# A change to a kernel

A Trainium2 kernel in raw Bass. Each change is traced through the code before it is run; then its result is given, and at the end why.

## The inputs

From the reference program:

~~~python
D_MODEL = 1024
BATCH = 1
SEQ = 2048
DEPTH = 2
N_META = 16
N_MIXERS = 2
N_CONV_LAYERS = (DEPTH + 1) // 2
N_GLA_LAYERS = DEPTH // 2
DN_ALPHA = (2 * DEPTH) ** 0.25
DN_BETA = (8 * DEPTH) ** -0.25
LN_EPS = 1e-5
RMS_EPS = 1e-6
CONV_CH = D_MODEL
CONV_TAPS = 31
CONV_IN = 3 * CONV_CH
GLA_HEADS = 4
GLA_DK = D_MODEL // 2
GLA_DV = D_MODEL
GLA_HK = GLA_DK // GLA_HEADS
GLA_HV = GLA_DV // GLA_HEADS
GLA_GATE_RANK = 16
GLA_TAU = 16.0
GLA_CHUNK = 64
GLA_IN = 2 * GLA_DK + 2 * GLA_DV + GLA_GATE_RANK
DEPTH_2 = 1
D_MIX = D_MODEL
D_ATTN = D_MIX // 2
D_POOL = D_MIX - D_ATTN
HEAD_DIM = 64
N_Q_HEADS = D_ATTN // HEAD_DIM
N_KV_HEADS = 2
Q_PER_KV = N_Q_HEADS // N_KV_HEADS
D_KV = N_KV_HEADS * HEAD_DIM
WINDOW = 128
BLOCK = 128
N_BUCKETS = 32
MAX_DISTANCE = 128
POOL_WINDOWS = (2, 4, 8, 16)
N_POOL_GROUPS = len(POOL_WINDOWS)
POOL_GROUP = D_POOL // N_POOL_GROUPS
D_IN = 2 * D_ATTN + 2 * D_KV + 2 * D_POOL
EPS = 1e-6
NEG = -1e30
_drawn_inputs = setup_inputs
def setup_inputs(seed=0):
    out = dict(first_inputs(seed))
    for name, value in second_inputs(seed + 1).items():
        if name != "x":
            out[name + "_2"] = value
    return out
def setup_inputs(seed=0):
    import zlib
    import numpy as np
    out = dict(_drawn_inputs(seed))
    spreads = {}
    factors = {'conv_b_in': 8.0,
     'conv_b_dw': 8.0,
     'conv_norm_g': 8.0,
     'conv_norm_b': 8.0,
     'conv_b_out': 2.975,
     'gla_b_a': 8.0,
     'gla_norm_g': 8.0,
     'attn_sink_2': 8.0}
    for name, (base, spread) in spreads.items():
        noise = np.random.default_rng([zlib.crc32(name.encode()), seed]).standard_normal(out[name].shape)
        drawn = base * np.exp(spread * noise) if base else spread * noise
        out[name] = __import__('jax').numpy.asarray(drawn.astype(out[name].dtype))
    for name, factor in factors.items():
        out[name] = (out[name] * factor).astype(out[name].dtype)
    return out
~~~

## The kernel

This version passes the check below. Parts that the changes do not touch are left out, as marked.

~~~python
from contextlib import ExitStack
import numpy as np
import concourse.bass as bass
from concourse import mybir
F32 = mybir.dt.float32
F16 = mybir.dt.float16
ACT = mybir.ActivationFunctionType
ALU = mybir.AluOpType
P = 128
D = 1024
KT = D // P
SEQ = 2048
META = 16
L = META + SEQ
# ... lines 15 to 20 left out
WS = 256.0
# ... lines 22 to 24 left out
PRM_TAP, PRM_BDW, PRM_BA, PRM_BG, PRM_BZ, PRM_NG, PRM_NB = 0, 31, 32, 33, 34, 35, 36
NPRM = 37
class Mem:
# ... lines 28 to 34 left out
    def sb(self, name, shape, dt=F32):
        return self.ctx.enter_context(self.nc.sbuf_tensor(f"{self.stage}_{name}", shape, dt))
    def ps(self, name, shape, dt=F32):
        return self.ctx.enter_context(self.nc.psum_tensor(f"{self.stage}_{name}", shape, dt))
    def sem(self, name):
        self.sems.append(self.nc.alloc_semaphore(name=f"{self.stage}_{name}"))
        return self.sems[-1]
class Ahead:
    def __init__(self, nc):
        self.nc, self.sem, self.count = nc, nc.alloc_semaphore(name="loaded_ahead"), 0
    def load(self, sp, dst, src):
        sp.dma_start(dst, src).then_inc(self.sem, 16)
        self.count += 16
def w_out_room(H):
    return H[:, :, :].rearrange("p k n -> p (k n)").bitcast(F32)[:, 0:KT * D].rearrange("p (k n) -> p k n", k=KT)
def w_out_rows(w_out):
    return w_out.rearrange("(k p) n -> p k n", p=P)
def three_pass(nc, out, w_hi, w_lo, x_hi, x_lo, first, last):
    nc.tensor.matmul(out, w_hi, x_hi, start=first, stop=False)
    nc.tensor.matmul(out, w_hi, x_lo, start=False, stop=False)
    return nc.tensor.matmul(out, w_lo, x_hi, start=False, stop=last)
def conv_mix(nc, ahead, next_w, xT, conv_w, conv_prm, gate_z, H_hi, H_lo, C):
    with ExitStack() as ctx:
# ... lines 58 to 81 left out
        s_ws, s_wh = m.sem("w_scaled"), m.sem("w_hi_done")
# ... lines 83 to 112 left out
        def c_tile(j):
            return C[:, j * L + META:(j + 1) * L]
        def ring_before(j):
            return j * (RING + 1)
        with nc.Block() as block:
            @block.sync
            def _(sp):
# ... lines 120 to 132 left out
                for j in range(KT + LAG):
                    if j < KT:
                        for i in (3 * j + 2, 3 * j + 3, 3 * j + 4):
                            if i < 3 * KT:
                                load_w(i)
                    if j >= LAG:
                        for t in range(NTT):
# ... lines 140 to 146 stand in the diff
            def _(act):
                nc.scalar.preload_act_table_set("silu_and_others")
                def split_w(j, s):
                    i = 3 * j + s
                    act.wait_ge(s_w[i % 2], 16 * (i // 2 + 1))
                    old = j - (3 if s == Z else 2)
                    if old >= 0:
                        act.wait_ge(s_mm[s], (old + 1) * NTT)
                    nc.scalar.activation(ws[:, i % 2, :], ws[:, i % 2, :], ACT.Copy, scale=WS).then_inc(s_ws, 1)
                    act.wait_ge(s_ws, i + 1)
                    nc.scalar.activation(rows(weights(0, j, s)), ws[:, i % 2, :], ACT.Copy).then_inc(s_wh, 1)
                def split_x(t):
                    act.wait_ge(s_x[t], 16)
                    nc.scalar.activation(H_hi[:, :, TO[t]:TO[t] + TW[t]], xs[:, :, TO[t]:TO[t] + TW[t]],
                                         ACT.Copy).then_inc(s_xh, 1)
                def gate(j, t):
# ... lines 163 to 166 left out
                    nc.scalar.activation(sig[:, i % 2, 0:w], bank(j, t, G), ACT.Tanh, scale=0.5 / WS,
                                         bias=col(j, PRM_BG)).then_inc(s_th, 1)
                    act.wait_ge(s_th, i + 1)
                    nc.scalar.activation(sig[:, i % 2, 0:w], sig[:, i % 2, 0:w], ACT.Copy, scale=0.5, bias=0.5).then_inc(s_sig, 1)
                def silu_z(j, t):
# ... lines 172 to 175 left out
                    nc.scalar.activation(sz[:, t % 2, 0:TW[t]], bank(j, t, Z), ACT.Silu, scale=1.0 / WS,
                                         bias=col(j, PRM_BZ)).then_inc(s_sz, 1)
                def start_sum(j):
# ... lines 179 to 181 left out
                    nc.scalar.activation(acc[:, :], window(j, TAPS - 1), ACT.Identity, scale=col(j, TAPS - 1),
                                         bias=col(j, PRM_BDW)).then_inc(s_init, 1)
                def start_c(j):
                    if j == 0:
                        act.wait_ge(s_xl, NTT)
                    nc.scalar.activation(c_tile(j), window(j, 0), ACT.Copy, scale=col(j, 0)).then_inc(s_base, 1)
                def product(j, i):
# ... lines 189 to 191 left out
                    nc.scalar.activation(prod[:, r % 2, :], window(j, i), ACT.Copy, scale=col(j, i)).then_inc(s_ring, 1)
                def read_sum(j):
# ... lines 194 to 196 left out
                    nc.scalar.activation(prod[:, r % 2, :], acc[:, :], ACT.Copy).then_inc(s_ring, 1)
                split_w(0, G)
# ... lines 199 to 201 left out
                nc.scalar.activation(pv[:, :, 0:TAPS], pv[:, :, 0:TAPS], ACT.Copy, scale=1.0 / WS).then_inc(s_ps, 1)
                nc.scalar.activation(pv[:, :, PRM_BA:PRM_BA + 1], pv[:, :, PRM_BA:PRM_BA + 1], ACT.Copy,
                                     scale=WS).then_inc(s_ps, 1)
                nc.scalar.activation(pv[:, :, PRM_BG:PRM_BG + 1], pv[:, :, PRM_BG:PRM_BG + 1], ACT.Copy,
                                     scale=0.5).then_inc(s_ps, 1)
                split_w(0, A)
                act.wait_ge(s_ps, 3)
                for j in range(KT + LAG):
# ... lines 210 to 214 left out
                    for t in range(NTT):
                        if j == 0 and t + 1 < NTT:
                            split_x(t + 1)
                        if j < KT:
                            gate(j, t)
                            if t == 0:
                                split_w(j, Z)
                            elif t in (1, 2) and j + 1 < KT:
                                split_w(j + 1, t - 1)
# ... lines 224 to 229 left out
            def _(pool):
# ... lines 231 to 233 left out
                def add(j, i):
# ... lines 235 to 240 left out
                    nc.gpsimd.tensor_tensor(c_tile(j), c_tile(j), prod[:, r % 2, :], ALU.add).then_inc(s_add, 1)
                def split_w(j, s):
                    i = 3 * j + s
                    pool.wait_ge(s_wh, i + 1)
                    nc.gpsimd.tensor_tensor(rows(weights(1, j, s)), ws[:, i % 2, :], rows(weights(0, j, s)),
                                            ALU.subtract).then_inc(s_wlp, 1)
                for j in range(KT + 1):
# ... lines 248 to 251 left out
                    for i in range(RING):
                        if i == 2 and 1 <= j < KT:
                            split_w(j, Z)
                        if i in (4, 6) and j + 1 < KT:
                            split_w(j + 1, (i - 4) // 2)
# ... lines 257 to 259 left out
            def _(pe):
                for n, (j, t, s) in enumerate(sections):
# ... lines 262 to 269 left out
                    for k in range(KT):
                        mm = three_pass(nc, bank(j, t, s), hi[:, k, :], lo[:, k, :], H_hi[:, k, TO[t]:TO[t] + TW[t]],
# ... lines 272 to 274 left out
            def _(dve):
                def split_w(j, s):
                    i = 3 * j + s
                    dve.wait_ge(s_wh, i + 1)
                    nc.vector.tensor_tensor(rows(weights(1, j, s)), ws[:, i % 2, :], rows(weights(0, j, s)),
                                            ALU.subtract).then_inc(s_wl, 1)
                def split_x(t):
                    dve.wait_ge(s_xh, t + 1)
                    nc.vector.scalar_tensor_tensor(out=H_lo[:, :, TO[t]:TO[t] + TW[t]], in0=xs[:, :, TO[t]:TO[t] + TW[t]], scalar=1.0,
                                                   in1=H_hi[:, :, TO[t]:TO[t] + TW[t]], op0=ALU.mult,
                                                   op1=ALU.subtract).then_inc(s_xl, 1)
# ... lines 286 to 307 left out
                def first_tokens():
                    dve.wait_ge(s_first, KT)
                    dve.wait_ge(s_wlp, 3 * KT - 3)
                    half = KT // 2
# ... lines 312 to 314 left out
                    for h in range(2):
# ... lines 316 to 322 left out
                        nc.vector.tensor_reduce(fsum[:, h * half:(h + 1) * half, :], room, mybir.AxisListType.X, ALU.add).then_inc(s_fs, 1)
                    dve.wait_ge(s_fs, 2)
                    bias = bass.AP(w.tensor, w.offset + PRM_BDW, [list(w.ap[0]), [NPRM, KT], [0, META]])
                    nc.vector.tensor_tensor(xs[:, :, 0:META], fsum[:, :, :], bias, ALU.add).then_inc(s_fs, 1)
# ... lines 327 to 347 left out
                nc.vector.tensor_tensor(c_tile(KT - 1), c_tile(KT - 1), acc[:, :], ALU.add).then_inc(s_end, 1)
class Row:
    def __init__(self, T, u):
        self.T, self.u = T, u
# ... lines 352 to 354 left out
        self.half = 2 * T + (u + 1) // 2
# ... lines 356 to 366 left out
GROUP = 4 * P
# ... lines 368 to 385 left out
def group_f32(M, k, T, start=None):
# ... lines 387 to 389 left out
def group_split(M, k, T, first=0, n=None, start=None):
# ... lines 391 to 400 left out
def out_layer(nc, ahead, next_loads, stage, rows_in, vecs, rows_out, M, H_hi, H_lo, conv=None, pre_g=None,
              gain=None):
    g_dram, b_dram, bias_dram = vecs
    with ExitStack() as ctx:
        m = Mem(nc, ctx, stage)
        w_hi = m.sb("w_hi", [P, KT, D], F16)
        w_lo = m.sb("w_lo", [P, KT, D], F16)
        w_in = w_out_room(H_hi)
        loaded = ahead.count
# ... lines 410 to 419 left out
        eps = m.sb("eps", [P, 3])
        po = [[m.ps(f"out{b}{h}", [P, 512]) for h in range(2)] for b in range(2)]
# ... lines 422 to 424 left out
        s_wh, s_wl = m.sem("w_hi_done"), m.sem("w_lo_done")
# ... lines 426 to 449 left out
        if conv is not None:
# ... lines 451 to 453 left out
            ones = m.sb("ones_over_d", [P, P])
# ... lines 455 to 457 left out
            p_mu, p_e2 = m.ps("mean", [P, GROUP]), m.ps("mean_of_squares", [P, GROUP])
            c_sq, c_e2 = m.sem("c_squared"), m.sem("c_sums_added")
            c_msq, c_var, c_sd, c_rs = m.sem("c_mean_sq"), m.sem("c_var"), m.sem("c_std"), m.sem("c_rstd")
            c_d, c_n, c_sl, c_m = m.sem("c_centred"), m.sem("c_normed"), m.sem("c_silu"), m.sem("c_gated")
# ... lines 462 to 480 left out
        with nc.Block() as block:
# ... lines 482 to 522 left out
            def _(pool):
# ... lines 524 to 527 left out
                for c, e in enumerate((LN_EPS / ALPHA ** 2, RMS_EPS, LN_EPS)):
                    nc.gpsimd.memset(eps[:, c:c + 1], e).then_inc(s_const, 1)
                if conv is not None:
                    nc.gpsimd.memset(ones[:, :], 1.0 / D).then_inc(s_const, 1)
# ... lines 532 to 546 left out
            def _(act):
                if bias_bc is not None:
                    act.wait_ge(s_vec, 16 * NVEC)
                    nc.scalar.activation(bias_bc[:, :], bias_bc[:, :], ACT.Copy, scale=1.0 / ALPHA).then_inc(s_bias, 1)
                if gain is not None:
                    act.wait_ge(s_gl, 16)
                    nc.scalar.activation(gs[:, :], gs[:, :], ACT.Copy, scale=WS).then_inc(s_gs, 1)
                    act.wait_ge(s_gs, 1)
                act.wait_ge(ahead.sem, loaded)
                for k in range(KT):
                    nc.scalar.activation(w_hi[:, k, :], w_in[:, k, :], ACT.Copy if gain is None else ACT.Identity,
                                         scale=WS if gain is None else gs[:, k % 2:k % 2 + 1]).then_inc(s_wh, 1)
                act.wait_ge(s_const, NCONST)
                scratch = act.alloc_register(f"{stage}_act_scratch")
                def squares(T):
                    w = group_cols(T)[1]
                    for k in range(KT):
# ... lines 564 to 568 left out
                        nc.scalar.activation(sl[:, k % 2, 0:w], group_f32(M, k, T, c0), ACT.Square).then_inc(c_sq, 1)
                def stats(T):
                    w = group_cols(T)[1]
                    act.wait_ge(c_e2, (T + 1) * KT + KT)
                    if not is_meta(T):
                        act.wait_ge(c_n, (T + 1) * KT)
                    nc.scalar.activation(rstd[:, 0:w], p_mu[:, 0:w], ACT.Square).then_inc(c_msq, 1)
                    act.wait_ge(c_var, T + 2)
                    nc.scalar.activation(rstd[:, 0:w], rstd[:, 0:w], ACT.Sqrt, bias=eps[:, 2:3]).then_inc(c_sd, 1)
                def tiles(T, ks):
                    w = group_cols(T)[1]
                    for k in ks:
                        n = (T + 1) * KT + k
                        act.wait_ge(c_n, n + 1)
# ... lines 583 to 587 left out
                        nc.scalar.activation(sl[:, k % 2, 0:w], group_f32(M, k, T, c0), ACT.Silu, scale=prm[:, 2 * k:2 * k + 1],
                                             bias=prm[:, 2 * k + 1:2 * k + 2]).then_inc(c_sl, 1)
                    for k in ks:
# ... lines 591 to 593 left out
                        nc.scalar.activation(group_split(M, k, T, start=c0)[0], sl[:, k % 2, 0:w], ACT.Copy).then_inc(c_hi, 1)
# ... lines 595 to 600 left out
                def step(row):
# ... lines 602 to 604 left out
                    if row.ok():
                        n, b = row.n, row.r % 2
                        act.wait_ge(s_mv, row.s + 1)
                        nc.scalar.activation(sd[0:n, b, 0:1], mv[0:n, b, 1:2], ACT.Sqrt, bias=eps[0:n, 0:1]).then_inc(s_sd, 1)
                    old = row.plus(-LT)
                    if old.ok():
                        for h in range(2):
                            act.wait_ge(s_tr, old.s * 2 + (h + 1))
                            first = fresh(act, scratch, old.first)
                            nc.scalar.activation(row_cols(H_hi, old, h, first), pt[h][:, :].rearrange("p (k n) -> p k n", k=4)[:, :, 0:old.n],
                                                 ACT.Copy).then_inc(s_th, 1)
                    if row.ok():
                        act.wait_ge(s_nm, row.s + 1)
                        nc.scalar.activation(t[0:n, row.r], t[0:n, row.r], ACT.Identity, scale=sd[0:n, b, 1:2],
                                             bias=sd[0:n, b, 2:3]).then_inc(s_u, 1)
                    if pre_g is not None:
                        o = row.plus(-2)
                        if o.ok():
# ... lines 623 to 627 left out
                            nc.scalar.activation(hn[0:n, b], t[0:n, o.r], ACT.Square, accum_out=s2[0:n, b, 0:1]).then_inc(s_sq, 1)
                            act.wait_ge(s_sq, o.s + 1)
                            nc.scalar.activation(s2[0:n, b, 1:2], s2[0:n, b, 0:1], ACT.Sqrt, scale=1.0 / D,
                                                 bias=eps[0:n, 1:2]).then_inc(s_sd2, 1)
# ... lines 632 to 634 left out
            def _(pe):
                def stats(T):
                    w = group_cols(T)[1]
                    for k in range(KT):
                        pe.wait_ge(s_const, NCONST)
                        if k == 0 and not is_meta(T):
                            pe.wait_ge(c_d, (T + 1) * KT)
# ... lines 642 to 645 left out
                def step(row):
                    if row.fixed and row.s == -1:
                        conv_part(stats, lambda T, ks: None, row)
                    if row.ok():
# ... lines 650 to 654 left out
                        for h in range(2):
                            for k in range(KT):
                                x_hi, x_lo = group_split(M, k, row.T, P * row.u if row.n == P else 0, n)
                                cols = slice(h * 512, h * 512 + 512)
                                if row.fixed and row.s == 0 and h == 0:
                                    pe.wait_ge(s_wl, k + 1)
                                mm = three_pass(nc, po[b][h][0:n, :], x_hi, x_lo, w_hi[:, k, cols], w_lo[:, k, cols],
                                                k == 0, k == KT - 1)
                        mm.then_inc(s_mm, 1)
                        conv_part(stats, lambda T, ks: None, row)
# ... lines 665 to 679 left out
            def _(dve):
                for k in range(KT):
                    dve.wait_ge(s_wh, k + 1)
                    nc.vector.scalar_tensor_tensor(out=w_lo[:, k, :], in0=w_in[:, k, :],
                                                   scalar=WS if gain is None else gs[:, k % 2:k % 2 + 1], in1=w_hi[:, k, :],
                                                   op0=ALU.mult, op1=ALU.subtract).then_inc(s_wl, 1)
                def stats(T):
                    w = group_cols(T)[1]
                    dve.wait_ge(c_e2, (T + 2) * KT)
                    dve.wait_ge(c_msq, T + 2)
                    nc.vector.tensor_tensor(rstd[:, 0:w], p_e2[:, 0:w], rstd[:, 0:w], ALU.subtract).then_inc(c_var, 1)
                    dve.wait_ge(c_sd, T + 2)
                    nc.vector.reciprocal(rstd[:, 0:w], rstd[:, 0:w]).then_inc(c_rs, 1)
                def tiles(T, ks):
                    w = group_cols(T)[1]
                    for k in ks:
                        c, n = group_f32(M, k, T), (T + 1) * KT + k
                        nc.vector.tensor_tensor(c, c, p_mu[:, 0:w], ALU.subtract).then_inc(c_d, 1)
                    for k in ks:
                        c, n = group_f32(M, k, T), (T + 1) * KT + k
                        dve.wait_ge(c_rs, T + 2)
                        dve.wait_ge(c_d, n + 1)
                        nc.vector.tensor_tensor(c, c, rstd[:, 0:w], ALU.mult).then_inc(c_n, 1)
                    for k in ks:
# ... lines 704 to 708 left out
                    for k in ks:
# ... lines 710 to 712 left out
                        nc.vector.tensor_tensor(lo, sl[:, k % 2, 0:w], hi, ALU.subtract).then_inc(c_lo, 1)
                def tiles2(T, ks):
                    for i in range(0, len(ks), 2):
                        tiles(T, ks[i:i + 2])
                def step(row):
                    if row.ok():
# ... lines 719 to 724 left out
                        for h in range(2):
                            xh = x[:, h * 512:h * 512 + 512]
                            nc.vector.scalar_tensor_tensor(out=xh, in0=po[b][h][0:n, :], scalar=1.0 / (WS * ALPHA), in1=xh,
# ... lines 728 to 739 left out
                    if row.ok():
# ... lines 741 to 744 left out
                        nc.vector.reciprocal(sd[0:n, b, 1:2], sd[0:n, b, 0:1]).then_inc(s_rs, 1)
# ... lines 746 to 748 left out
                    if pre_g is not None:
                        o = row.plus(-3)
                        if o.ok():
                            q = o.r % 2
                            dve.wait_ge(s_sd2, o.s + 1)
                            nc.vector.reciprocal(s2[0:o.n, q, 2:3], s2[0:o.n, q, 1:2]).then_inc(s_rs2, 1)
# ... lines 755 to 758 left out
                    if old.ok():
                        for h in range(2):
                            dve.wait_ge(s_th, 2 * old.s + (h + 1))
                            nc.vector.tensor_tensor(row_cols(H_lo, old, h),
                                                    pt[h][:, :].rearrange("p (k n) -> p k n", k=4)[:, :, 0:old.n],
                                                    row_cols(H_hi, old, h), ALU.subtract).then_inc(s_tl, 1)
                    conv_part(stats, tiles2, row)
                row_loop(dve, step, LT, ROUNDS)
def conv_out(nc, ahead, next_loads, rows_in, vecs, rows_out, norm_prm, gate_z, M, H_hi, H_lo):
    g_dram, b_dram, bias_dram = vecs
    with ExitStack() as ctx:
        m = Mem(nc, ctx, "co")
        R = 3
        GROUPS = ((0, META + 2 * P), (META + 2 * P, 2 * P)) + tuple((META + g * GROUP, GROUP) for g in range(1, SEQ // GROUP))
        GROUP_OF = (0,) * 3 + (1,) * 2 + (2,) * 4 + (3,) * 4 + (4,) * 4
        STATS = {0: 2, 3: 3, 7: 4}
        NORMS = {0: (1, range(KT)), 1: (2, range(4)), 2: (2, range(4, 8)), 4: (3, range(4)), 5: (3, range(4, 8)),
                 8: (4, range(4)), 9: (4, range(4, 8))}
        UNITS = {0: (1, range(KT))}
        UNITS.update({4 * T + u - 7: (T, range(2 * u, 2 * u + 2)) for T in (2, 3, 4) for u in range(4)})
# ... lines 779 to 785 stand in the diff
        mv = m.sb("mean_var", [P, 2, 2])
        sd = m.sb("std", [P, 2, 3])
        eps = m.sb("eps", [P, 2])
        ident = m.sb("ident", [P, P])
        ones = m.sb("ones_over_d", [P, P])
        prm = m.sb("norm_prm", [P, 2 * KT])
        sq = m.sb("c_squares", [P, 2, GROUP])
        sl = m.sb("silu", [P, R, GROUP])
        sz = m.sb("silu_z", [P, R, GROUP])
        po = [[m.ps(f"out{b}{h}", [P, 512]) for h in range(2)] for b in range(2)]
# ... lines 796 to 801 stand in the diff
        s_in = [m.sem(f"rows_loaded{q}") for q in range(4)]
        s_st = [m.sem(f"h_stored{q}") for q in range(4)]
        s_xb, s_mm, s_t, s_bn, s_mv = (m.sem("bias_added"), m.sem("out_psum"), m.sem("residual_sum"), m.sem("bn_stats_done"),
                                       m.sem("mean_var_done"))
# ... lines 806 to 810 left out
        c_msq, c_var, c_sd, c_rs = m.sem("c_mean_sq"), m.sem("c_var"), m.sem("c_std"), m.sem("c_rstd")
        c_d, c_n, c_sl, c_m = m.sem("c_centred"), m.sem("c_normed"), m.sem("c_silu"), m.sem("c_gated")
# ... lines 813 to 822 left out
        def c_tile(T, k):
            return M[:, k * L + GROUPS[T][0]:k * L + sum(GROUPS[T])]
        def c_half(T, k, lo, first=0, n=None):
            c0, w = GROUPS[T]
            first += 2 * (k * L + c0) + lo * w
            return M16[:, first:first + (w if n is None else n)]
        def units(eng, s):
            T, ks = UNITS.get(s, (0, ()))
            for k in ks:
# ... lines 832 to 834 left out
                eng.wait_ge(s_lh, 2)
            else:
                eng.wait_ge(s_h, s + 1)
        with nc.Block() as block:
# ... lines 839 to 844 stand in the diff
                    sp.dma_start(tile(s), dram_rows(rows_in, s)).then_inc(s_in[s % 4], 16)
                def load_gate(T, k):
                    n, (c0, w) = T * KT + k, GROUPS[T]
                    if n >= R:
# ... lines 849 to 853 left out
                def vector(buf, v, sem):
                    sp.dma_start(buf[:, :], bass.AP(v.tensor, v.offset, [[0, P], [1, D]])).then_inc(sem, 16)
# ... lines 856 to 865 left out
                for s in range(NS + 1):
# ... lines 867 to 873 left out
                    if s == LAST - 2:
                        sp.wait_ge(s_mm, 2 * (LAST - 3))
                        for dst, src in next_loads:
                            ahead.load(sp, dst, src)
# ... lines 878 to 881 left out
            def _(pool):
                nc.gpsimd.memset(ones[:, :], 1.0 / D).then_inc(s_ones, 1)
# ... lines 884 to 892 left out
                def gate(T, k):
                    n, w = T * KT + k, GROUPS[T][1]
# ... lines 895 to 897 left out
                def low(T, k):
                    n, w = T * KT + k, GROUPS[T][1]
                    pool.wait_ge(c_hi, n + 1)
                    nc.gpsimd.tensor_tensor(c_half(T, k, 1), sl[:, n % R, 0:w], c_half(T, k, 0), ALU.subtract).then_inc(c_lo, 1)
                def gated(T, ks):
                    for i, k in enumerate(ks):
                        gate(T, k)
                        if i:
                            low(T, ks[i - 1])
                    if len(ks):
                        low(T, ks[-1])
# ... lines 909 to 921 left out
                    if s + 1 < NS:
                        add_bias(s + 1)
            @block.scalar
            def _(act):
# ... lines 926 to 942 stand in the diff
                    if n == 0:
                        act.wait_ge(s_prm, 16)
                    if n >= R:
                        act.wait_ge(c_lo, n - R + 1)
                    nc.scalar.activation(sl[:, n % R, 0:w], c_tile(T, k), ACT.Silu, scale=prm[:, 2 * k:2 * k + 1],
                                         bias=prm[:, 2 * k + 1:2 * k + 2]).then_inc(c_sl, 1)
                def high(T, k):
                    n, w = T * KT + k, GROUPS[T][1]
                    act.wait_ge(c_m, n + 1)
                    nc.scalar.activation(c_half(T, k, 0), sl[:, n % R, 0:w], ACT.Copy).then_inc(c_hi, 1)
                def gated(T, ks, beside=None):
                    for i, k in enumerate(ks):
                        if i == 0:
                            silu(T, k)
                        if i + 1 < len(ks):
                            silu(T, ks[i + 1])
# ... lines 959 to 983 stand in the diff
                            act.wait_ge(s_tr, 2 * (s - 2) + h + 1)
                            nc.scalar.activation(H_hi[:, 4 * h:4 * h + 4, first:first + n],
                                                 pt[h][:, :].rearrange("p (k n) -> p k n", k=4)[:, :, 0:n], ACT.Copy).then_inc(s_th, 1)
                    if s < NS:
                        n, b = n_of(s), s % 2
                        act.wait_ge(s_mv, s + 1)
                        nc.scalar.activation(sd[0:n, b, 0:1], mv[0:n, b, 1:2], ACT.Sqrt, bias=eps[0:n, 0:1]).then_inc(s_sd, 1)
                        act.wait_ge(s_nm, s + 1)
# ... lines 992 to 1012 stand in the diff
                    for h in range(2):
                        if s == LAST:
                            pe.wait_ge(s_lh, h + 1)
                        elif h == 0:
# ... lines 1017 to 1022 left out
                            mm = nc.tensor.transpose(pt[h][:, q * P:q * P + n], tile(s)[:, c:c + P], ident[0:n, 0:n])
                        mm.then_inc(s_tr, 1)
                stats(0)
                stats(1)
                for s in range(NS + 2):
# ... lines 1028 to 1033 stand in the diff
                            for k in range(KT):
                                if s == 0:
                                    pe.wait_ge(s_wl, h * KT + k + 1)
                                at = first_of(s) - GROUPS[T][0]
                                c = slice(h * 512, h * 512 + 512)
                                mm = three_pass(nc, po[s % 2][h][0:n, :], c_half(T, k, 0, at, n), c_half(T, k, 1, at, n),
                                                w_hi[:, k, c], w_lo[:, k, c], k == 0, k == KT - 1)
                            mm.then_inc(s_mm, 1)
                    if s == 2:
                        pe.wait_ge(s_id, 2)
                    if s >= 2:
                        transposes(s - 2)
                    if s in STATS:
# ... lines 1047 to 1081 stand in the diff
                        normed(*NORMS[s])
                    if s < NS:
                        n, b, x = n_of(s), s % 2, tile(s)
                        dve.wait_ge(s_xb, s + 1)
                        for h in range(2):
                            xh = x[:, h * 512:h * 512 + 512]
                            dve.wait_ge(s_mm, 2 * s + h + 1)
                            nc.vector.scalar_tensor_tensor(out=xh, in0=po[b][h][0:n, :], scalar=1.0 / (WS * ALPHA), in1=xh,
# ... lines 1090 to 1096 left out
                        nc.vector.reciprocal(sd[0:n, b, 1:2], sd[0:n, b, 0:1]).then_inc(s_rs, 1)
# ... lines 1098 to 1100 left out
                    if s == LAST:
                        for h in range(2):
                            c = slice(h * 512, h * 512 + 512)
# ... lines 1104 to 1108 left out
                    if s >= 2:
                        n, first = n_of(s - 2), first_of(s - 2)
                        for h in range(2):
                            dve.wait_ge(s_th, 2 * (s - 2) + h + 1)
                            nc.vector.tensor_tensor(H_lo[:, 4 * h:4 * h + 4, first:first + n],
                                                    pt[h][:, :].rearrange("p (k n) -> p k n", k=4)[:, :, 0:n],
                                                    H_hi[:, 4 * h:4 * h + 4, first:first + n], ALU.subtract).then_inc(s_tl, 1)
                    if s in STATS:
                        finish(STATS[s])
GH = 4
DK = D // 2 // GH
DV = D // GH
# ... lines 1121 to 1145 left out
def gla_mix(nc, ahead, next_w, w_heads, w_gate, M, H_hi, H_lo):
    with ExitStack() as ctx:
# ... lines 1148 to 1175 left out
        zero, one, eps = cst[:, 0:1], cst[:, 1:2], cst[:, 2:3]
        loaded = ahead.count
# ... lines 1178 to 1183 left out
        s_wh, s_wl, s_wg = m.sem("w_hi_done"), m.sem("w_lo_done"), m.sem("gate_w_loaded")
# ... lines 1185 to 1252 left out
        with nc.Block() as block:
# ... lines 1254 to 1318 left out
            def _(act):
                nc.scalar.preload_act_table_set("natural_log_exp_and_others")
                act.wait_ge(ahead.sem, loaded)
                for h in range(2):
                    nc.scalar.activation(wa[0][:, 4 * h:4 * h + 4, :].rearrange("p k n -> p (k n)"), gla_slot(M, h), ACT.Copy,
                                         scale=WS).then_inc(s_wh, 1)
                def split(hd, qs):
                    for q in qs:
# ... lines 1327 to 1335 left out
                        nc.scalar.activation(piece(q)[0], staged(hd, q), ACT.Copy, scale=WS).then_inc(s_wh, 1)
                split(0, range(PIECES))
                act.wait_ge(s_c, NCONST + 2)
                for c in range(NG):
                    act.wait_ge(s_a1p, c + 1)
                    if c == 0:
                        nc.scalar.activation(a1m[:, :], p_lg[0:32, 0:META], ACT.Copy, scale=1.0 / WS).then_inc(s_a1, 1)
                    else:
                        r = slice(32 * (c - 1), 32 * c)
                        nc.scalar.activation(a1[r, :], (p_k, p_q)[c % 2][r, :], ACT.Copy, scale=1.0 / WS).then_inc(s_a1, 1)
# ... lines 1346 to 1643 left out
BAND = 3 * P
NBLK = SEQ // P
HEADS = 2 * QT
PITCH = 4 * P
WCOLS = KT * 2 * P
# ... lines 1649 to 1661 left out
def attn_first_loads(M, w_kv, w_tiles):
    half = [slice(h * (WCOLS // 2), (h + 1) * (WCOLS // 2)) for h in range(2)]
    return [(attn_slot(M, 2 * i + h), w[:, half[h]]) for i, w in enumerate((w_kv, w_tiles[0])) for h in range(2)]
def attn_mix(nc, ahead, next_w, w_tiles, onehot, rel_bias, sink, copies, M, H_hi, H_lo):
    with ExitStack() as ctx:
        m = Mem(nc, ctx, "at")
        wst = m.sb("w_stage", [P, 2, WCOLS // 2])
        w = [m.sb("w_hi", [P, 2, KT, P], F16), m.sb("w_lo", [P, 2, KT, P], F16)]
        kT = m.sb("kT", [P, SEQ])
        v = m.sb("v", [P, NBLK, P])
        bias = m.sb("bias", [P, HEADS * BAND])
# ... lines 1673 to 1686 left out
        loaded = ahead.count
# ... lines 1688 to 1693 left out
        s_wh, s_wl = m.sem("w_hi_done"), m.sem("w_lo_done")
# ... lines 1695 to 1719 left out
        with nc.Block() as block:
            @block.sync
            def _(sp):
# ... lines 1723 to 1725 left out
                def load(p):
                    for h in range(2):
                        sp.wait_ge(s_wl, 2 * p + (h + 1))
                        cols = slice(h * (WCOLS // 2), (h + 1) * (WCOLS // 2))
                        src = w_tiles[p, :, cols] if isinstance(p, int) else \
                            w_tiles[bass.ds(p, 1), :, cols].rearrange("a p n -> (a p) n")
                        sp.dma_start(wst[:, h, :], src).then_inc(s_w[h], 16)
# ... lines 1733 to 1835 left out
            def _(pe):
# ... lines 1837 to 1905 left out
                def tile(p, last):
                    for n in range(NBLK):
                        U, g, u, T = p * NBLK + n, p * 4 + n // 4, n % 4, n // 4
                        scores(U, g, n)
                        ks = range(4 * (u % 2), 4 * (u % 2) + 4)
# ... lines 1911 to 2024 left out
def pool_mix(nc, ahead, next_w, w_pool_in, pool_w, pool_scale, edges, M, H_hi, H_lo):
# ... lines 2026 to 2029 left out
    with ExitStack() as ctx:
        m = Mem(nc, ctx, "pl")
        wst = m.sb("w_stage", [P, 2, WCOLS // 2])
        w = [m.sb("w_hi", [P, 2, KT, 2 * P], F16), m.sb("w_lo", [P, 2, KT, 2 * P], F16)]
# ... lines 2034 to 2045 left out
        s_wh, s_wl = m.sem("w_hi_done"), m.sem("w_lo_done")
# ... lines 2047 to 2052 left out
        loaded = ahead.count
# ... lines 2054 to 2210 left out
def final_layer(nc, ahead, post_g, rows_in, rows_out, M, H_hi):
    with ExitStack() as ctx:
        m = Mem(nc, ctx, "fo")
        w_hi, w_lo = m.sb("w_hi", [P, KT, D], F16), m.sb("w_lo", [P, KT, D], F16)
        w_in = w_out_room(H_hi)
        loaded = ahead.count
# ... lines 2217 to 2220 left out
        eps = m.sb("eps", [P, 1])
        po = [[m.ps(f"out{b}{h}", [P, 512]) for h in range(2)] for b in range(2)]
        s_wh, s_wl = m.sem("w_hi_done"), m.sem("w_lo_done")
# ... lines 2224 to 2319 left out
def program(nc, xT, x_rows, conv_w, conv_prm, norm_prm, conv_w_out, conv_b_out, ln_g, ln_b, gla_w, gla_w_a, gla_w_gate,
# ... lines 2321 to 2326 left out
    with ExitStack() as ctx:
        H_hi = ctx.enter_context(nc.sbuf_tensor("H_hi", [P, KT, L], F16))
        H_lo = ctx.enter_context(nc.sbuf_tensor("H_lo", [P, KT, L], F16))
        M = ctx.enter_context(nc.sbuf_tensor("mixed", [P, KT * L], F32))
        ahead = Ahead(nc)
# ... lines 2332 to 2398 left out
~~~

## The check

Each version is built for the chip and then run in the instruction-level simulator with its race detector on. The run must end, and the outputs must be finite and agree with the reference within bounds. A version can fail by a data race, a semaphore race, a deadlock, NaN or inf, wrong values, a read of memory that it has not written, or a refusal by the build. The simulator fills memory that was never written with NaN and refuses most reads of bytes that still belong to an earlier tile. The race detector takes semaphore waits and drains, with what follows from them, as order. Queue order serves between TensorE's matmuls and transposes, except in the row-tile case below; on another engine it does not order a compute instruction's write after an earlier compute instruction's read, whatever the distance. It also counts as data races, when nothing orders them, two engines on one PSUM bank and 32-partition quadrant, reads included; two matmuls from different row tiles of one tiling mode into one bank and quadrant; and two Pool instructions in which different Q7 cores both read or both write the same 16 partitions, the cores being counted from each operand's start partition. A wait on an engine's compute instruction covers its earlier compute instructions. Most reads of SBUF or PSUM bytes last written under another tensor's name are refused, padding included.

## Change 1, to the kernel above

~~~diff
--- before.py
+++ after.py
@@ -140,7 +140,9 @@
                             sp.wait_ge(s_sz, (j - LAG) * NTT + t + 1)
                             sp.dma_start(gate_z[j - LAG][:, TO[t]:TO[t] + TW[t]], sz[:, t % 2, 0:TW[t]]).then_inc(s_szo[t % 2], 16)
                 sp.wait_ge(s_mm[Z], KT * NTT)
-                ahead.load(sp, w_out_room(H_hi), w_out_rows(next_w))
+                for h in range(2):
+                    c = slice(h * 512, h * 512 + 512)
+                    ahead.load(sp, w_out_room(H_hi)[:, :, c], w_out_rows(next_w)[:, :, c])
                 sp.wait_ge(s_szo[0], 16 * 3 * KT)
                 sp.wait_ge(s_szo[1], 16 * 2 * KT)
             @block.scalar
@@ -779,7 +781,7 @@
         w_hi = m.sb("w_hi", [P, KT, D], F16)
         w_lo = m.sb("w_lo", [P, KT, D], F16)
         w_in = w_out_room(H_hi)
-        loaded = ahead.count
+        loaded = [ahead.count - 16, ahead.count]
         t = m.sb("rows", [P, 4, D])
         g_bc, b_bc, bias_bc = m.sb("g_bc", [P, D]), m.sb("b_bc", [P, D]), m.sb("bias_bc", [P, D])
         st = m.sb("bn_stats", [P, 2, 12])
@@ -796,6 +798,13 @@
         pt = [m.ps(f"tr{h}", [P, 512]) for h in range(2)]
         p_mu, p_e2 = m.ps("mean", [P, GROUP]), m.ps("mean_of_squares", [P, GROUP])
         M16 = M.bitcast(F16)
+        def mean(T):
+            return (po[1][0] if T == 1 else p_mu)[:, 0:GROUPS[T][1]]
+        def spread_of(T):
+            return (po[1][1] if T == 1 else p_e2)[:, 0:GROUPS[T][1]]
+        def mean_sq(T):
+            w = GROUPS[T][1]
+            return t[:, 3, T * 512:T * 512 + w] if T < 2 else sq[:, 0, 0:w]
         s_wh, s_wl = m.sem("w_hi_done"), m.sem("w_lo_done")
         s_vec, s_bv, s_prm = m.sem("vectors_loaded"), m.sem("bias_loaded"), m.sem("prm_loaded")
         s_ones, s_id, s_eps, s_bias = m.sem("ones_set"), m.sem("ident_set"), m.sem("eps_set"), m.sem("bias_scaled")
@@ -839,6 +848,8 @@
             @block.sync
             def _(sp):
                 def load_row(s):
+                    if s == 3:
+                        sp.wait_ge(c_var, 2)
                     if s >= 4:
                         sp.wait_ge(s_st[s % 4], 16 * (s // 4))
                         sp.wait_ge(s_tr, 2 * (s - 4) + 2)
@@ -926,17 +937,16 @@
                 nc.scalar.preload_act_table_set("sqrt_and_others")
                 act.wait_ge(s_eps, 2)
                 def square(T, k):
-                    if T >= 1 and k == 0:
+                    if T >= 3 and k == 0:
                         act.wait_ge(c_var, T)
-                    elif T >= 1 or k >= 2:
+                    if T >= 1 or k >= 2:
                         act.wait_ge(c_e2, T * KT + k - 1)
                     nc.scalar.activation(sq[:, k % 2, 0:GROUPS[T][1]], c_tile(T, k), ACT.Square).then_inc(c_sq, 1)
                 def mean_square(T):
-                    w = GROUPS[T][1]
                     act.wait_ge(c_e2, T * KT + KT)
-                    nc.scalar.activation(sq[:, 0, 0:w], p_mu[:, 0:w], ACT.Square).then_inc(c_msq, 1)
+                    nc.scalar.activation(mean_sq(T), mean(T), ACT.Square).then_inc(c_msq, 1)
                     act.wait_ge(c_var, T + 1)
-                    nc.scalar.activation(p_e2[:, 0:w], p_e2[:, 0:w], ACT.Sqrt, bias=eps[:, 1:2]).then_inc(c_sd, 1)
+                    nc.scalar.activation(spread_of(T), spread_of(T), ACT.Sqrt, bias=eps[:, 1:2]).then_inc(c_sd, 1)
                 def silu(T, k):
                     n, w = T * KT + k, GROUPS[T][1]
                     act.wait_ge(c_n, n + 1)
@@ -959,25 +969,23 @@
                         high(T, k)
                         if beside:
                             beside(k)
-                def split_w(h):
-                    for k in range(KT):
-                        c = slice(h * 512, h * 512 + 512)
-                        nc.scalar.activation(w_hi[:, k, c], w_in[:, k, c], ACT.Copy, scale=WS).then_inc(s_wh, 1)
                 def next_squares(k):
-                    for i in ((2 * k - 8, 2 * k - 7) if k >= 4 else ()):
-                        square(1, i)
+                    if k + 2 < KT:
+                        square(1, k + 2)
                 for k in range(KT):
                     square(0, k)
-                act.wait_ge(ahead.sem, loaded)
-                split_w(0)
+                square(1, 0)
+                square(1, 1)
                 mean_square(0)
                 act.wait_ge(s_bv, 16)
                 nc.scalar.activation(bias_bc[:, :], bias_bc[:, :], ACT.Copy, scale=1.0 / ALPHA).then_inc(s_bias, 1)
                 gated(0, range(KT), next_squares)
-                split_w(1)
                 mean_square(1)
                 for s in range(NS + 2):
                     gated(*UNITS.get(s, (0, ())))
+                    if s in STATS:
+                        square(STATS[s], 0)
+                        square(STATS[s], 1)
                     if s >= 2:
                         n, first = n_of(s - 2), first_of(s - 2)
                         for h in range(2):
@@ -992,21 +1000,22 @@
                         nc.scalar.activation(tile(s), tile(s), ACT.Identity, scale=sd[0:n, b, 1:2],
                                              bias=sd[0:n, b, 2:3]).then_inc(s_u, 1)
                     if s in STATS:
-                        for k in range(KT):
+                        for k in range(2, KT):
                             square(STATS[s], k)
                         mean_square(STATS[s])
             @block.tensor
             def _(pe):
                 def stats(T):
                     w = GROUPS[T][1]
-                    if T:
+                    if T >= 2:
                         pe.wait_ge(c_n, T * KT)
-                    else:
+                    elif T == 0:
                         pe.wait_ge(s_ones, 1)
                     for k in range(KT):
-                        nc.tensor.matmul(p_mu[:, 0:w], ones[:, :], c_tile(T, k), start=(k == 0), stop=(k == KT - 1))
+                        nc.tensor.matmul(mean(T), ones[:, :], c_tile(T, k), start=(k == 0), stop=(k == KT - 1))
+                    for k in range(KT):
                         pe.wait_ge(c_sq, T * KT + k + 1)
-                        nc.tensor.matmul(p_e2[:, 0:w], ones[:, :], sq[:, k % 2, 0:w], start=(k == 0),
+                        nc.tensor.matmul(spread_of(T), ones[:, :], sq[:, k % 2, 0:w], start=(k == 0),
                                          stop=(k == KT - 1)).then_inc(c_e2, 1)
                 def transposes(s):
                     n = n_of(s)
@@ -1028,6 +1037,8 @@
                     if s < NS:
                         T, n = GROUP_OF[s], n_of(s)
                         pe.wait_ge(c_lo, (T + 1) * KT)
+                        if s == 1:
+                            pe.wait_ge(c_n, 2 * KT)
                         for h in range(2):
                             if s >= 2:
                                 pe.wait_ge(s_t, 2 * (s - 2) + h + 1)
@@ -1047,35 +1058,37 @@
                         stats(STATS[s])
             @block.vector
             def _(dve):
-                def split_w(h):
-                    for k in range(KT):
-                        c = slice(h * 512, h * 512 + 512)
+                def split_w(h, ks):
+                    c = slice(h * 512, h * 512 + 512)
+                    dve.wait_ge(ahead.sem, loaded[h])
+                    for k in ks:
+                        nc.vector.tensor_scalar(w_hi[:, k, c], w_in[:, k, c], WS, None, ALU.mult).then_inc(s_wh, 1)
+                    for k in ks:
                         dve.wait_ge(s_wh, h * KT + k + 1)
                         nc.vector.scalar_tensor_tensor(out=w_lo[:, k, c], in0=w_in[:, k, c], scalar=WS, in1=w_hi[:, k, c],
                                                        op0=ALU.mult, op1=ALU.subtract).then_inc(s_wl, 1)
                 def finish(T):
-                    w = GROUPS[T][1]
                     dve.wait_ge(c_msq, T + 1)
-                    nc.vector.tensor_tensor(p_e2[:, 0:w], p_e2[:, 0:w], sq[:, 0, 0:w], ALU.subtract).then_inc(c_var, 1)
+                    nc.vector.tensor_tensor(spread_of(T), spread_of(T), mean_sq(T), ALU.subtract).then_inc(c_var, 1)
                     dve.wait_ge(c_sd, T + 1)
-                    nc.vector.reciprocal(p_e2[:, 0:w], p_e2[:, 0:w]).then_inc(c_rs, 1)
+                    nc.vector.reciprocal(spread_of(T), spread_of(T)).then_inc(c_rs, 1)
                 def normed(T, ks):
-                    w = GROUPS[T][1]
                     def scaled(k):
                         dve.wait_ge(c_d, T * KT + k + 1)
-                        nc.vector.tensor_tensor(c_tile(T, k), c_tile(T, k), p_e2[:, 0:w], ALU.mult).then_inc(c_n, 1)
+                        nc.vector.tensor_tensor(c_tile(T, k), c_tile(T, k), spread_of(T), ALU.mult).then_inc(c_n, 1)
                     dve.wait_ge(c_rs, T + 1)
                     for i, k in enumerate(ks):
-                        nc.vector.tensor_tensor(c_tile(T, k), c_tile(T, k), p_mu[:, 0:w], ALU.subtract).then_inc(c_d, 1)
+                        nc.vector.tensor_tensor(c_tile(T, k), c_tile(T, k), mean(T), ALU.subtract).then_inc(c_d, 1)
                         if i:
                             scaled(ks[i - 1])
                     scaled(ks[-1])
                 for i, e in enumerate((LN_EPS / ALPHA ** 2, LN_EPS)):
                     nc.vector.memset(eps[:, i:i + 1], e).then_inc(s_eps, 1)
-                split_w(0)
+                split_w(0, range(KT // 2))
                 finish(0)
                 normed(0, range(KT))
-                split_w(1)
+                split_w(0, range(KT // 2, KT))
+                split_w(1, range(KT))
                 finish(1)
                 for s in range(NS + 2):
                     if s in NORMS:
~~~

### Trace

1. Hunks in order.
   - conv_mix SP: one load of `w_out_room(H_hi)` becomes two column halves, both on `ahead.sem`.
   - conv_out: `loaded` becomes `[ahead.count - 16, ahead.count]`.
   - New helpers: `mean(T)` and `spread_of(T)` use `po[1][0]` and `po[1][1]` for T = 1. `mean_sq(T)` uses `t[:, 3, ...]` for T < 2.
   - SP: `load_row(3)` gains a wait `c_var >= 2`.
   - ACT: `square` and `mean_square` are changed, its `split_w` and its wait on `ahead.sem` are gone, and group 1's squares and the first two of the STATS squares move earlier.
   - PE: `stats` does all mean matmuls first, its first wait changes, and row 1 gains `c_n >= 2 * KT`.
   - DVE: it now makes `w_hi` itself with `tensor_scalar` and waits on `ahead.sem`, and it uses the helpers.

2. The split load. `for h in range(2)` issues `ahead.load(sp, w_out_room(H_hi)[:, :, c], ...)` twice, and each does `dma_start(...).then_inc(self.sem, 16)`. No wait stands between them. With a count of B before, the count becomes B+16 and then B+32. The guard `sp.wait_ge(s_mm[Z], KT * NTT)` still stands before both, so the room in `H_hi` is as free as before. The column halves are disjoint, so the two writes do not clash.

3. Who waits on them? In conv_out `loaded = [B+16, B+32]`, provided nothing was added to `ahead.count` between. After two memsets of `eps` the DVE calls `split_w(0, range(KT // 2))`, whose first act is `dve.wait_ge(ahead.sem, loaded[0])`, that is B+16. Does B+16 mean that half 0 landed? The sum B+16 can be reached by any 16 of the 32 unit increments. The Trainium skill (DMA: Bandwidth & Descriptors) states that two DMAs in flight on one semaphore let a wait for the first count pass before the first has landed, because early engine completions of the second fill the count. It also states that issuing on the same queue does not order two DMAs.

4. Could something else finish the first DMA before the second is issued, or both before conv_out begins? After the loop SP waits only on `s_szo[0]` and `s_szo[1]`, which count the gate stores. Those stores were issued before the weight loads, so they say nothing of them. The purpose of `Ahead` is also to leave the load open across stages, with the wait in the next stage. No printed line closes it. The wait for B+16 can therefore be met by increments of either DMA, and `w_in[:, k, 0:512]` is read by `tensor_scalar` with no sound order after its load.

5. Does the old code have that shape? It had one load and a wait for the full count. `attn_first_loads` gives four loads, but each printed later stage takes a single `loaded = ahead.count`, the full sum of the loads issued before it. The second new wait, B+32, is of that sound kind. Only `loaded[0]` is partial.

6. The wait for group 1's PSUM. `stats(1)` has no first wait, and its matmuls write `po[1][0]` and `po[1][1]`. In conv_out PE next writes these with row 1's output, after `pe.wait_ge(c_n, 16)`. DVE raises `c_n` to 16 in `normed(1, range(KT))` at s = 0, before row 0's residual sum. That `c_n` covers the DVE's reads of both banks, and ACT's Sqrt precedes through `c_sd` and `c_rs`. No bank is shared between engines at that time. Row 0 uses `po[0]`.

7. Does the wait in row 1 block a predecessor? `normed(1)` needs `finish(1)`, which needs `c_msq` 2, from `mean_square(1)` after `gated(0, ...)`. That needs PE only for `stats(0)` and `stats(1)`, issued before the row loop. No cycle appears there.

8. ACT squares, by hand. `square(1, 0)` waits `c_e2 >= 7`: matmul k = 6 was the last reader of `sq[:, 0]`. `square(1, 1)` waits for 8. `next_squares(0)` to `next_squares(5)` give squares 2 to 7 with waits 9 to 14. PE supplies these in `stats(1)` as each `c_sq` arrives. At s = 0, `square(2, 0)` waits 15 and `square(2, 1)` waits 16; both are met by `stats(1)`. `square(2, 2)` waits 17, supplied by `stats(2)` after row 0's matmuls. `square(3, 0)` waits `c_var >= 3` from `finish(2)` at s = 0, and `mean_sq(2)` lies in `sq[:, 0]`; for T = 2 the earlier results lie in `t`, so dropping that wait is sound.

9. `mean_sq(0)` fills `t[:, 3, 0:272]` (16 + 256 columns) and `mean_sq(1)` fills `t[:, 3, 512:768]`. ACT writes them and `finish` reads them after `c_msq`, under the name of `t`. Row 3's load waits `c_var >= 2`, which covers both reads. Whether that SP wait stands before loads needed by `gated(0)` depends on lines 856 to 873, which are left out; nothing is claimed of them.

10. `stats(T)` with means first: for T = 2, `c_n >= 16` covers the DVE's reads of `p_mu` and `p_e2` for group 0. `mean_square` waits all `c_e2`, issued after every mean matmul on the same engine, so the mean is complete.

11. DVE split. `tensor_scalar(..., WS, None, ALU.mult)` takes SBUF fp32 and writes SBUF fp16, which fits the engine. `s_wh` rises by one per k in order 0–3, 4–7, 8–15, and the subtraction waits for `h * KT + k + 1`, so the same-engine read is held by a semaphore. PE waits `s_wl`, later on the DVE than each `w_hi` write. The removed ACT wait on `ahead.sem` guarded the removed split and, through `s_wh`, DVE's subtraction, which now stands behind DVE's own waits on `ahead.sem`; ACT's later writes to `H_hi` follow transposes that come after all sixteen `s_wl`.

12. Weighing. The rest closes on printed lines, except the place of `load_row(3)`. The partial wait on `ahead.sem` does not depend on a schedule: both loads are always open together, and DVE's first wait asks for the first sixteen. The forecast is a semaphore race at that wait; the unordered read of `w_in` is the same fault seen as data, and a deadlock through the unseen SP lines is a weaker second.

Verdict before the run: it fails with a semaphore race (chance of passing: 8 in 100).

### Result

The version failed with a semaphore race.

~~~text
SemaphoreRace: DVE (I-6823) waits for semaphore $100 loaded_ahead >= 16, which can be met by SP (I-185) (incremented it to 16) and also by SP (I-186) (incremented it to 32): on hardware the wait may pass after either.
~~~

## Trying a fix

Steps 3 and 4 found this: I-185 and I-186 are the two column halves, B is 0, and I-6823 is DVE's wait for `loaded[0]`, 16. The repair can order the second increment after the first sixteen; an SP wait between the loads does it without another semaphore.

~~~diff
--- before.py
+++ after.py
@@ -143,4 +143,6 @@
                 for h in range(2):
                     c = slice(h * 512, h * 512 + 512)
+                    if h:
+                        sp.wait_ge(ahead.sem, ahead.count)
                     ahead.load(sp, w_out_room(H_hi)[:, :, c], w_out_rows(next_w)[:, :, c])
                 sp.wait_ge(s_szo[0], 16 * 3 * KT)
~~~

SP waits for 16 before it issues the second half, so only the first half can supply DVE's 16, and the 32 still means both. The new wait needs only a DMA whose guard has passed, so it cannot block. The main risk was there before: `load_row(3)` waits for `c_var` 2, and a gate load placed behind it in left-out SP lines could deadlock. The other printed orders close. Chance of passing: 72 in 100.

The patched version passed the check.

The run confirms that `sp.wait_ge(ahead.sem, ahead.count)` for h = 1 closes the race and that the left-out SP lines do not deadlock; it was not run on a chip. The patch cures the fault, as the second half's increments follow the sixteen that DVE counts. It also adds more order than DVE needs: the two halves are no longer in flight together. DVE can still start on half 0 while half 1 loads.

## Why change 1 failed

The rule is in the Trainium skill's DMA page: with two DMAs in flight on one semaphore, a wait for the first count can pass on early engine completions of the second, and one queue does not order completion. Before the change, one load and a wait for its full count protected `w_in`.

A chip could read stale weights here: the page reports stale partitions of a freshly landed chunk observed on trn2 under this pattern. For this kernel that is not run.

The trace in hindsight. The forecast was right. Steps 3 and 4 decided it.

Step 8 holds on recount: the wait is `T * KT + k - 1`, so `square(2, 0)` waits for 2*8 + 0 - 1 = 15, and 16 for k = 1; the figures 7, 8, 9 to 14 and 17 hold too.

Step 9 left `load_row(3)` open because the lines that call it are left out. The patched version keeps that wait, since the repair touches only the second load, and it passed, so the deadlock named as a weaker second did not occur there. The PSUM sharing closed in step 6 is likewise unchanged in the patched version.

To carry over. When one DMA is split in two and a consumer waits for the first part alone, check that no other DMA in flight increments the semaphore of that wait, unless its increment is ordered after the wait or after the increments that the wait counts. A partial count on a shared semaphore identifies the DMA that has landed only if each increment that the wait does not count is ordered after the wait or after the increments that it counts.
